# Head rows of the down projection: high and low activation parts stacked in one stationary operand, with a shared activation buffer and a two-step residual add

A Trainium2 kernel in raw Bass, reviewed for correctness before it was run.

## The reference

~~~python
import jax, jax.numpy as jnp
from jax import lax
import numpy as np
D_MODEL = 1024
BATCH = 1
SEQ = 2048
DEPTH = 1
DEC_BATCH = 8
DEC_SEQ = 4
PAST_LEN = 16384
PAGE_SIZE = 128
N_META = 16
D_MIX = D_MODEL
D_POOL = D_MIX // 2
D_REC = D_MIX - D_POOL
POOL_WINDOWS = (2, 4, 8, 16)
N_POOL_GROUPS = len(POOL_WINDOWS)
POOL_GROUP = D_POOL // N_POOL_GROUPS
POOL_BUF = max(POOL_WINDOWS) - 1
REC_HEAD_F = 128
N_REC_HEADS = D_REC // REC_HEAD_F
REC_HEAD_I = D_REC // N_REC_HEADS
REC_CHUNK = 64
D_FF = 2816
CONV_W = 3
D_IN = D_POOL + 4 * D_REC
EPS = 1e-6
kernel_name = 'hymba_pool_hgrn2_convffn_step'
def rmsnorm(x, g):
    xf = x.astype(jnp.float32)
    y = xf * lax.rsqrt(jnp.mean(xf * xf, axis=-1, keepdims=True) + EPS)
    return (y * g.astype(jnp.float32)).astype(x.dtype)
def pool_mix(u, prev, start, w_pool, scale):
    N, T, _ = u.shape
    uf = u.astype(jnp.float32)
    ext = jnp.concatenate([prev.astype(jnp.float32), uf], axis=1)
    c = jnp.concatenate([jnp.zeros((N, 1, D_POOL), jnp.float32), jnp.cumsum(ext, axis=1)], axis=1)
    pos = start + jnp.arange(T)
    P = POOL_BUF
    outs = []
    for gi, w in enumerate(POOL_WINDOWS):
        cs = c[:, :, gi * POOL_GROUP:(gi + 1) * POOL_GROUP]
        win_sum = cs[:, P + 1:P + 1 + T] - cs[:, P + 1 - w:P + 1 - w + T]
        cnt = jnp.minimum(pos + 1, w).astype(jnp.float32)
        outs.append(win_sum / cnt[None, :, None] - uf[:, :, gi * POOL_GROUP:(gi + 1) * POOL_GROUP])
    m = jnp.stack(outs, axis=2)
    y = jnp.einsum('ntgc,gcd->ntgd', m, w_pool.astype(jnp.float32)).reshape(N, T, D_POOL)
    y = y * scale.astype(jnp.float32)
    return y.astype(u.dtype), ext[:, -POOL_BUF:].astype(prev.dtype)
def gla_chunk(S, q, k, g, v):
    C = q.shape[2]
    G = jnp.cumsum(g, axis=2)
    causal = jnp.tril(jnp.ones((C, C), bool))
    diff = G[:, :, :, None, :] - G[:, :, None, :, :]
    decay = jnp.exp(jnp.where(causal[:, :, None], diff, -jnp.inf))
    A = jnp.einsum('nhtd,nhsd,nhtsd->nhts', q, k, decay)
    o = jnp.einsum('nhts,nhsv->nhtv', A, v) + jnp.einsum('nhtd,nhdv->nhtv', q * jnp.exp(G), S)
    G_last = G[:, :, -1:, :]
    S_new = jnp.exp(G_last[:, :, 0, :])[..., None] * S + jnp.einsum('nhsd,nhsv->nhdv', k * jnp.exp(G_last - G), v)
    return o, S_new
def hgrn2_mix(z, S0, lb, g_norm, lead):
    N, T, _ = z.shape
    zf = z.astype(jnp.float32)
    q, f, i, gate = jnp.split(zf, 4, axis=-1)
    q = jax.nn.silu(q) * REC_HEAD_F ** -0.5
    log_f = jnp.logaddexp(jnp.log(lb), jnp.log1p(-lb) + jax.nn.log_sigmoid(f))
    k = (1.0 - lb) * jax.nn.sigmoid(-f)
    heads = lambda a, d: a.reshape(N, T, N_REC_HEADS, d).transpose(0, 2, 1, 3)
    q, k, log_f = heads(q, REC_HEAD_F), heads(k, REC_HEAD_F), heads(log_f, REC_HEAD_F)
    v = heads(i, REC_HEAD_I)
    S = S0.astype(jnp.float32)
    o, S = gla_chunk(S, q[:, :, :lead], k[:, :, :lead], log_f[:, :, :lead], v[:, :, :lead])
    rest = T - lead
    if rest > 0:
        n_c = rest // REC_CHUNK
        blocks = lambda a: a[:, :, lead:].reshape(N, N_REC_HEADS, n_c, REC_CHUNK, a.shape[-1]).transpose(2, 0, 1, 3, 4)
        def step(S, xs):
            o_c, S = gla_chunk(S, *xs)
            return S, o_c
        S, o_rest = lax.scan(step, S, (blocks(q), blocks(k), blocks(log_f), blocks(v)))
        o_rest = o_rest.transpose(1, 2, 0, 3, 4).reshape(N, N_REC_HEADS, rest, REC_HEAD_I)
        o = jnp.concatenate([o, o_rest], axis=2)
    o = o.transpose(0, 2, 1, 3)
    o = o * lax.rsqrt(jnp.mean(o * o, axis=-1, keepdims=True) + EPS) * g_norm.astype(jnp.float32)
    o = o.reshape(N, T, D_REC) * jax.nn.silu(gate)
    return o.astype(z.dtype), S
def conv_ffn(h, prev, w_a, w_b, conv_w, conv_b, w_down):
    T = h.shape[1]
    a = h @ w_a
    b = h @ w_b
    ext = jnp.concatenate([prev.astype(a.dtype), a], axis=1)
    ac = conv_b + sum(conv_w[j] * ext[:, j:j + T] for j in range(CONV_W))
    y = (jax.nn.gelu(ac, approximate=False) * b) @ w_down
    return y, ext[:, -(CONV_W - 1):].astype(prev.dtype)
def trunk_layer(x, pool_prev, pool_start, S0, conv_prev, lead, n1, w_in, w_pool, pool_scale, lb, g_norm,
                w_out, n2, w_a, w_b, conv_w, conv_b, w_down):
    h = rmsnorm(x, n1)
    z = h @ w_in
    y_pool, pool_new = pool_mix(z[..., :D_POOL], pool_prev, pool_start, w_pool, pool_scale)
    y_rec, S_new = hgrn2_mix(z[..., D_POOL:], S0, lb, g_norm, lead)
    x = x + jnp.concatenate([y_pool, y_rec], axis=-1) @ w_out
    y_ffn, conv_new = conv_ffn(rmsnorm(x, n2), conv_prev, w_a, w_b, conv_w, conv_b, w_down)
    return x + y_ffn, pool_new, S_new, conv_new
def setup_inputs(seed: int = 0) -> dict:
    key = jax.random.key(seed)
    ks = jax.random.split(key, 21)
    nrm = lambda k, shape, s: jax.random.normal(k, shape, jnp.float32) * s
    return {
        'x_prompt': nrm(ks[0], (BATCH, SEQ, D_MODEL), 1.0),
        'x_sample': nrm(ks[1], (DEC_BATCH, DEC_SEQ, D_MODEL), 1.0),
        'state_pool': nrm(ks[2], (DEPTH, DEC_BATCH, POOL_BUF, D_POOL), 1.0),
        'state_rec': nrm(ks[3], (DEPTH, DEC_BATCH, N_REC_HEADS, REC_HEAD_F, REC_HEAD_I), 0.3),
        'state_conv': nrm(ks[4], (DEPTH, DEC_BATCH, CONV_W - 1, D_FF), 1.0),
        'meta_tokens': nrm(ks[5], (N_META, D_MODEL), 1.0),
        'norm1_g': 1.0 + nrm(ks[6], (DEPTH, D_MODEL), 0.02),
        'w_in': nrm(ks[7], (DEPTH, D_MODEL, D_IN), D_MODEL ** -0.5),
        'w_pool': nrm(ks[8], (DEPTH, N_POOL_GROUPS, POOL_GROUP, POOL_GROUP), POOL_GROUP ** -0.5),
        'pool_scale': 1.0 + nrm(ks[9], (DEPTH, D_POOL), 0.02),
        'lb_raw': nrm(ks[10], (DEPTH, D_REC), 0.1),
        'rec_norm_g': 1.0 + nrm(ks[11], (DEPTH, REC_HEAD_I), 0.02),
        'w_out': nrm(ks[12], (DEPTH, D_MIX, D_MODEL), D_MIX ** -0.5),
        'norm2_g': 1.0 + nrm(ks[13], (DEPTH, D_MODEL), 0.02),
        'w_a': nrm(ks[14], (DEPTH, D_MODEL, D_FF), D_MODEL ** -0.5),
        'w_b': nrm(ks[15], (DEPTH, D_MODEL, D_FF), D_MODEL ** -0.5),
        'conv_w': nrm(ks[16], (DEPTH, CONV_W, D_FF), CONV_W ** -0.5),
        'conv_b': nrm(ks[17], (DEPTH, D_FF), 0.01),
        'w_down': nrm(ks[18], (DEPTH, D_FF, D_MODEL), D_FF ** -0.5),
        'final_g': 1.0 + nrm(ks[19], (D_MODEL,), 0.02),
    }
def reference(x_prompt, x_sample, state_pool, state_rec, state_conv, meta_tokens, norm1_g, w_in, w_pool,
              pool_scale, lb_raw, rec_norm_g, w_out, norm2_g, w_a, w_b, conv_w, conv_b, w_down, final_g):
    lb_all = jnp.cumsum(jax.nn.softmax(lb_raw.astype(jnp.float32), axis=0), axis=0)
    lb_all = lb_all - lb_all[:1]
    B = x_prompt.shape[0]
    xp = jnp.concatenate([jnp.broadcast_to(meta_tokens[None].astype(x_prompt.dtype), (B, N_META, D_MODEL)), x_prompt], axis=1)
    xs = x_sample
    pool_p0 = jnp.zeros((B, POOL_BUF, D_POOL), state_pool.dtype)
    rec_p0 = jnp.zeros((B, N_REC_HEADS, REC_HEAD_F, REC_HEAD_I), jnp.float32)
    conv_p0 = jnp.zeros((B, CONV_W - 1, D_FF), state_conv.dtype)
    pool_p, rec_p, conv_p, pool_s, rec_s, conv_s = [], [], [], [], [], []
    for l in range(DEPTH):
        lp = (norm1_g[l], w_in[l], w_pool[l], pool_scale[l], lb_all[l], rec_norm_g[l], w_out[l], norm2_g[l],
              w_a[l], w_b[l], conv_w[l], conv_b[l], w_down[l])
        xp, pp, sp, cp = trunk_layer(xp, pool_p0, 0, rec_p0, conv_p0, N_META, *lp)
        xs, ps, ss, cs = trunk_layer(xs, state_pool[l], PAST_LEN, state_rec[l], state_conv[l], xs.shape[1], *lp)
        pool_p.append(pp); rec_p.append(sp.astype(state_rec.dtype)); conv_p.append(cp)
        pool_s.append(ps); rec_s.append(ss.astype(state_rec.dtype)); conv_s.append(cs)
    y_prompt = rmsnorm(xp, final_g)[:, N_META:]
    y_sample = rmsnorm(xs, final_g)
    return (y_prompt, y_sample, jnp.stack(pool_p), jnp.stack(rec_p), jnp.stack(conv_p),
            jnp.stack(pool_s), jnp.stack(rec_s), jnp.stack(conv_s))
_drawn_inputs = setup_inputs
def setup_inputs(seed=0):
    import zlib
    import numpy as np
    out = dict(_drawn_inputs(seed))
    spreads = {}
    factors = {'meta_tokens': 4.452,
     'pool_scale': 5.268,
     'rec_norm_g': 6.982,
     'norm2_g': 2.751,
     'conv_b': 8.0,
     'final_g': 2.843}
    for name, (base, spread) in spreads.items():
        noise = np.random.default_rng([zlib.crc32(name.encode()), seed]).standard_normal(out[name].shape)
        drawn = base * np.exp(spread * noise) if base else spread * noise
        out[name] = __import__('jax').numpy.asarray(drawn.astype(out[name].dtype))
    for name, factor in factors.items():
        out[name] = (out[name] * factor).astype(out[name].dtype)
    return out
~~~

## The kernel before

This version passed the check below.

Parts that the change does not touch are left out, as marked.

~~~python
from contextlib import ExitStack, contextmanager
import numpy as np
import concourse.bass as bass
from concourse import mybir
F32 = mybir.dt.float32
F32R = mybir.dt.float32r
ALU = mybir.AluOpType
ACT = mybir.ActivationFunctionType
P = 128
D_MODEL = 1024
SEQ = 2048
DEC_BATCH = 8
DEC_SEQ = 4
N_META = 16
D_POOL = 512
POOL_BUF = 15
HEADS = 4
D_FF = 2816
EPS = 1e-6
Q_SCALE = float(P) ** -0.5
WINDOWS = (2, 4, 8, 16)
SAMPLES = DEC_BATCH * DEC_SEQ
HEAD = N_META + SAMPLES
SEQS = 1 + DEC_BATCH
BLOCK = 512
BLOCKS = SEQ // BLOCK
TILES = BLOCK // P
WIDE = HEAD + BLOCK
CUT = HEAD + BLOCK // 2
FRONT, BACK = slice(0, CUT), slice(CUT, WIDE)
KD = D_MODEL // P
FT = D_FF // P
UNIT = 1024
UNITS = 96
U_F, U_Q, U_V, U_U, U_GATE, U_OUT, U_UP, U_DOWN = 0, 4, 8, 12, 16, 20, 28, 72
LEVELS = 7
HEAD_LEVELS = 4
EXT = POOL_BUF + N_META
NEXT_AT = 3
TOKEN_BANKS = ((0, 1), (2, 3), (4, 5), (6, 7))
FIRST_TOKEN_BANKS = ((2, 3), (1, 0), (5, 6), (7, 4))
FIRST_HALF_BANKS = (5, 6, 7, 4, 0)
CONV_OUT_BANKS = (3, 6, 7)
U_BEHIND = {0: 1, 2: 2, 4: 3}
POOLED_BEHIND = {0: 0, 1: 1, 3: 2, 10: 3}
GATE_BEHIND = ({5: 0, 7: 1, 8: 2, 10: 3}, {2: 1, 6: 2, 10: 3})
SILU_BEHIND = {10: 0, 11: 1, 12: 2, 13: 3}
PRODUCT_BEHIND = {12 + g: g for g in range(HEADS)}
LOW_BEHIND = ({13: (0,), 14: (1,), 15: (2, 3)}, {12 + g: (g,) for g in range(HEADS)})
AHEAD = [{TILES * (h - 1) - 2 + n: (h, (2 * n, 2 * n + 1)) for h in (2, 3) for n in range(4)}]
AHEAD.append({**AHEAD[0], **{3 * (h - 1) + n: (h, (3 * n, 3 * n + 1, 3 * n + 2)[:3 - n // 2]) for h in (1, 2) for n in range(3)}})
C_IDENT = 0
C_MASK = C_IDENT + P
C_RESET = C_MASK + (1 + LEVELS) * P
C_HMASK = C_RESET + WIDE
C_SEQ = C_HMASK + (1 + HEAD_LEVELS) * HEAD
C_COUNT = C_SEQ + SEQS
C_END = C_COUNT + len(WINDOWS) * N_META
# ... lines 59 to 85 left out
class Order:
# ... lines 87 to 93 left out
    @contextmanager
    def loop(self, lo, hi, marks):
        base, n = self.base, self.n
        with self.engine.Fori(lo, hi) as i:
# ... lines 98 to 101 left out
def trunk_step(nc, x_prompt, x_sample, state_pool, state_rec, state_conv, meta_tokens, vectors, w_in, w_pool,
               w_out, w_a, w_b, w_down, final_g, tables,
               y_prompt, y_sample, pool_prompt, rec_prompt, conv_prompt, pool_sample, rec_sample, conv_sample):
    with ExitStack() as ctx:
        def sb(name, shape, dt=F32):
            return ctx.enter_context(nc.sbuf_tensor(name, shape, dt))
        def sem(name):
            return ctx.enter_context(nc.semaphore(name))
        h_hi = sb("h_hi", [P, KD, WIDE], F32R)
        h_lo = sb("h_lo", [P, KD, WIDE], F32R)
        x_tok = sb("x_tok", [P, TILES + 1, D_MODEL])
        with nc.sbuf_tensor("w_raw", [P, 4, 2, UNIT], F32) as w_raw:
            pass
        w_both = sb("w_both", [P, 4, 2, UNIT], F32R)
        w_lo = w_both[:, :, 0, :]
        w_hi = w_both[:, :, 1, :]
        w_split = nc.dram_tensor("w_split", [UNITS, P, 2 * UNIT], F32, kind="Internal").ap()
        with nc.sbuf_tensor("pooled", [P, HEADS, WIDE], F32) as pooled:
            pass
        act_hi = sb("act_hi", [P, 2, WIDE], F32R)
        act_lo = sb("act_lo", [P, 2, WIDE], F32R)
        tab = sb("tab", [P, C_END])
        vec = sb("vec", [P, V_END])
        wp = sb("wp", [P, HEADS, P])
        state = sb("state", [P, HEADS, P])
        conv_hist = sb("conv_hist", [P, FT, 2])
        u_hist = sb("u_hist", [P, HEADS, POOL_BUF])
        norms = sb("norms", [P, 4, TILES + 1])
        sumsq, var, rstd, rtmp = (norms[:, i, :] for i in range(4))
        osumsq = sb("osumsq", [P, TILES + 1, HEADS])
        ovar = sb("ovar", [P, (TILES + 1) * HEADS])
        orstd = sb("orstd", [P, (TILES + 1) * HEADS])
        ortmp = sb("ortmp", [P, (TILES + 1) * HEADS])
        lb = sb("lb", [P, 4, HEADS])
        f_rest = lb[:, 3, :]
        o_junk = sb("o_junk", [P, P])
        g_end = sb("g_end", [P, HEADS, TILES])
        arena = sb("arena", [P, 24956])
        ps = ctx.enter_context(nc.psum_tensor("ps", [P, 8, 512], F32))
# ... lines 141 to 315 left out
        def _(sp):
# ... lines 317 to 344 left out
            def body(b):
# ... lines 346 to 372 left out
                for n in range(2):
                    cols = slice(n * 512, (n + 1) * 512)
                    for j in range(2):
# ... lines 376 to 378 left out
                        if (n, j) == (0, 1 if isinstance(b, int) else 0):
# ... lines 380 to 383 left out
                            for t in range(TILES):
                                sp.dma_start(x_next[:, t, :],
                                             x_prompt[bass.ds((b + 1) % BLOCKS * BLOCK + P * t, P), :]).then_inc(
                                                 x_next_loaded[t], 16)
                            sp.dma_start(fg, final_g.rearrange("(a d) -> a d", a=1).broadcast_to([P, D_MODEL])
# ... lines 389 to 392 left out
            def store_y(b):
                for t in range(TILES):
                    sp.wait_ge(out_ready, 4 * b + t + 1)
                    sp.dma_start(y_prompt[bass.ds(b * BLOCK + P * t, P), :], x_tok[:, t, :]).then_inc(y_stored[t], 16)
            def tables_and_states():
                sp.dma_start(tab[:, P:C_END], tables[:, P:C_END]).then_inc(tab_loaded, 16)
# ... lines 399 to 403 left out
            for t in range(TILES):
                sp.dma_start(x_tok[:, t, :], x_prompt[P * t:P * (t + 1), :]).then_inc(x_loaded[t], 16)
                if t == 0:
                    sp.dma_start(tab[:, 0:P], tables[:, 0:P]).then_inc(ident_loaded, 16)
                if t == 1:
                    sp.dma_start(x_tok[0:N_META, TILES, :], meta_tokens).then_inc(hx_loaded, 16)
                    sp.dma_start(x_tok[N_META:HEAD, TILES, :], x_sample).then_inc(hx_loaded, 16)
            body(0)
            for s in range(2, 4):
# ... lines 413 to 427 left out
        def _(pool):
            def units(j):
                for s in range(4):
                    pool.wait_ge(w_loaded[s], 16 * (j + 1))
                    nc.gpsimd.tensor_scalar(w_hi[:, s, :], w_raw[:, s, 0, :], 1.0, 1.0, ALU.mult, ALU.mult).then_inc(
                        w_hi_ready, 1)
                    pool.wait_ge(w_hi_ready, 4 * j + s + 1)
                    nc.gpsimd.tensor_tensor(w_lo[:, s, :], w_raw[:, s, 0, :], w_hi[:, s, :].bitcast(F32),
                                            ALU.subtract).then_inc(w_ready, 1)
            def ahead(b):
                for h in (1, 2, 3) if isinstance(b, int) else (2, 3):
# ... lines 439 to 450 left out
        def _(pe):
            def three(out, lhs, rhs, first, last):
                nc.tensor.matmul(out, lhs[0], rhs[0], start=first, stop=False)
                nc.tensor.matmul(out, lhs[1], rhs[0], start=False, stop=False)
# ... lines 455 to 478 left out
            MAIN = slice(HEAD, WIDE)
            def row_transposes(n, t, first_bank, bank_free):
                pe.wait_ge(xn_ready, n + t + 1)
                for half in range(2):
                    if t >= bank_free:
                        pe.wait_ge(t32_ready, 2 * (n + t - bank_free) + half + 1)
                    rows_turned(t, half, first_bank + half)
            def rows_turned(t, half, to):
                    for k in range(4):
                        last = nc.tensor.transpose(
# ... lines 489 to 498 left out
                w = wslot(s, KD)
                pieces = ((ps[:, front, 0:CUT], FRONT), (ps[:, back, HEAD:CUT], BACK))
                for k in range(KD):
                    for n, (lhs, rhs) in enumerate(((w[0], h_hi), (w[1], h_hi), (w[0], h_lo))):
                        for out, cols in pieces:
                            last = nc.tensor.matmul(out, lhs[:, k, :], rhs[:, k, cols], start=(k, n) == (0, 0),
                                                    stop=(k, n) == (KD - 1, 2))
                return last
            def feature_tile(b, u, banks):
                weights(b, u, u % 4, u // 4)
                if isinstance(banks, tuple):
                    last = features_wide(u % 4, *banks)
                else:
                    last = features(u % 4, ps[:, banks, :], MAIN)
                last.then_inc(unit_done, 1)
            def token_product(out, cols, k, kk, w):
                return three(out, (h_hi[:, k, cols], h_lo[:, k, cols]), (w[0][:, kk, :], w[1][:, kk, :]),
                             k == 0, k == KD - 1)
            def token_tiles(b, u0, banks, hbank, hd, units=range(4)):
                for i in units:
                    weights(b, u0 + i, (u0 + i) % 4, (u0 + i) // 4)
                    w = wslot((u0 + i) % 4, 2)
                    for kk in range(2):
                        for t in range(TILES + hd):
                            cols = main(t) if t < TILES else slice(0, HEAD)
                            out = ps[:, banks[t], :] if t < TILES else ps[0:HEAD, hbank, :]
                            last = token_product(out, cols, 2 * i + kk, kk, w)
                    last.then_inc(unit_done, 1)
            def token_rows(b, hd, t):
                pe.wait_ge(xn_ready, 8 * b + 4 + t + 1)
                for half in range(2):
                    rows_turned(t, half, (FIRST_TOKEN_BANKS if hd else TOKEN_BANKS)[t][half])
            def out_by_token(b):
                def product(half, t, i, slot):
                    for kk in range(2):
                        last = token_product(ps[:, TOKEN_BANKS[t][half], :], main(t), 2 * i + kk, kk, wslot(slot, 2))
                    return last
# ... lines 536 to 589 left out
            def first_out_and_norm():
# ... lines 591 to 596 left out
                for i in range(4):
                    weights(0, U_OUT + 4 + i, i, U_OUT // 4 + 1)
                    order = ((TILES, hx1_product), (0, x1_product), (1, x1_product))
                    for t, done in order if i else order[1:] + order[:1]:
                        if not i and t == TILES:
                            pe.wait_ge(x1_ready, 2)
                        last = product(t, i)
                        if i == 3:
                            last.then_inc(done, 1)
                for i in range(4):
# ... lines 607 to 611 left out
                    if i == 2:
                        pe.wait_ge(x1_ready, 4)
                        token_rows(0, 1, 0)
                    if i == 3:
# ... lines 616 to 618 left out
            def attention(b, hd):
# ... lines 620 to 638 left out
                def kd_transposed(i):
# ... lines 640 to 645 left out
                    if not (isinstance(n, int) and n < 2):
                        pe.wait_ge(s_ready, n - 1)
                    nc.tensor.transpose(ps[:, 5, 0:P], kd[:, h % 2, win(w)], ident).then_inc(kdt_done, 1)
                def outputs(i):
                    h, w, n = i // TILES, i % TILES, 16 * b + i
# ... lines 651 to 658 left out
                    if not (isinstance(n, int) and n < 1):
                        pe.wait_ge(s_ready, n)
                    nc.tensor.matmul(o, qe[:, h % 2, win(w)], state[:, h, :], start=False, stop=True).then_inc(o_done, 1)
                    pe.wait_ge(kdt_ready, n + (2 if i + 1 < HEADS * TILES else 1))
                    nc.tensor.matmul(ps[:, 5, P:2 * P], kd_tok[:, i % 2, :], v_tok[:, w, hc], start=True,
# ... lines 664 to 818 left out
            def up(b, hd):
                def first_pair():
# ... lines 821 to 829 left out
                    for m in range(4):
                        features(m, ps[:, 2 * (m % 2) + m // 2, BLOCK // 2:BLOCK], slice(HEAD + BLOCK // 2, WIDE)).then_inc(
                            unit_done, 1)
                def pair(j):
# ... lines 834 to 889 left out
                        pair(j)
            def conv_out_half(half):
                if half:
                    pe.wait_ge(conv_out_taken, 1)
                else:
                    pe.wait_ge(hb_taken, FT)
                    pe.wait_ge(act_ready, FT)
                for f in range(11 * half, 11 * half + 11):
                    last = nc.tensor.transpose(ps[0:16, CONV_OUT_BANKS[f % 11 // 4], win(f % 11 % 4)], conv_out[:, f, :], ident)
                last.then_inc(conv_out_t, 1)
            def down(b, hd):
                for n in range(2):
                    def ktile(i, kk, slot, wk, first, fin):
                        d = 2 * FT * b + FT * n + 2 * i + kk
                        pe.wait_ge(act_lo_ready, d + 1)
                        for t in range(TILES + hd):
                            if n and hd and first and t == 3:
                                pe.wait_ge(x2_ready, 8 * b + 2)
                            cols = main(t) if t < TILES else slice(0, HEAD)
                            out = ps[:, down_bank(n, t, hd), :] if t < TILES else ps[0:HEAD, down_bank(n, t, hd), :]
                            last = three(out, (act_hi[:, kk, cols], act_lo[:, kk, cols]),
                                         [w[:, slot, wk * 512:(wk + 1) * 512] for w in (w_hi, w_lo)], first, fin)
                        return last
                    def pair(i, slot, first):
                        weights(b, U_DOWN + 12 * n + i, slot, U_DOWN // 4 + 3 * n + i // 4)
                        ktile(i, 0, slot, 0, first, False).then_inc(act0_used, 1)
                        ktile(i, 1, slot, 1, False, False).then_inc(unit_done, 1)
                    if n and hd:
                        pe.wait_ge(conv_out_taken, 2)
                    if not n and hd:
                        pe.wait_ge(a_taken, FT)
                        pe.wait_ge(act_ready, FT - 1)
                        pe.wait_ge(hb_taken, FT - 1)
                    pair(0, 0, True)
                    if not n and hd:
                        for half in range(2):
                            pair(1 + half, 1 + half, False)
                            conv_out_half(half)
                    if n:
                        for i in range(1, NEXT_AT):
# ... lines 930 to 978 left out
        def _(act):
# ... lines 980 to 984 left out
            def head_square(n):
                act.wait_ge(squared, n)
                nc.scalar.activation(junk[0:HEAD, :], x_tok[0:HEAD, TILES, :], ACT.Square,
                                     accum_out=sumsq[0:HEAD, TILES:TILES + 1]).then_inc(hsquared, 1)
            def root_guess(v, out, ready, value, signal):
                act.wait_ge(ready, value)
                own.mark(nc.scalar.activation(out, v, ACT.Ln))
                own.settle()
# ... lines 993 to 1024 left out
            def head_recurrence(take_u):
                take_u(0)
                for h in range(HEADS):
                    act.wait_ge(hkdt_done, h + 1)
                    if h:
                        act.wait_ge(hs_done, h)
                    nc.scalar.copy(kd_tok[0:HEAD, 0, :], ps[0:HEAD, 5, 0:P]).then_inc(hkdt_ready, 1)
                    if h:
                        head_states_out(h - 1)
# ... lines 1034 to 1037 left out
                    act.wait_ge(hof_done, h + 1)
                    nc.scalar.copy(o_feat, ps[:, 4, 0:HEAD]).then_inc(hof_ready, 1)
                    act.wait_ge(ho_done, h + 1)
                    nc.scalar.copy(o_tok[0:HEAD, TILES, win(h)], ps[0:HEAD, 4, 0:P]).then_inc(ho_taken, 1)
                    act.wait_ge(ho_taken, h + 1)
                    if h:
                        act.wait_ge(ho_squared, h)
                    nc.scalar.activation(o_junk[0:HEAD, :], o_tok[0:HEAD, TILES, win(h)], ACT.Square,
                                         accum_out=osumsq[0:HEAD, TILES, h:h + 1]).then_inc(ho_squared, 1)
                    if h + 1 < HEADS:
                        take_u(h + 1)
                head_states_out(HEADS - 1)
            def body(b, hd):
# ... lines 1051 to 1134 left out
                def kd_tokens(i):
                    n = 16 * b + i
                    act.wait_ge(kdt_done, n + 1)
                    if not (isinstance(n, int) and n < 2):
                        act.wait_ge(su_done, n - 1)
                    nc.scalar.copy(kd_tok[:, i % 2, :], ps[:, 5, 0:P]).then_inc(kdt_ready, 1)
                kd_tokens(0)
                for i in range(HEADS * TILES):
# ... lines 1143 to 1145 left out
                    act.wait_ge(o_done, n + 1)
                    nc.scalar.copy(o_tok[:, w, win(h)], ps[:, 4, 0:P]).then_inc(o_taken, 1)
                    act.wait_ge(o_taken, n + 1)
                    if not (isinstance(n, int) and n == 0):
                        act.wait_ge(o_squared, n)
                    nc.scalar.activation(o_junk[:, :], o_tok[:, w, win(h)], ACT.Square,
                                         accum_out=osumsq[:, w, h:h + 1]).then_inc(o_squared, 1)
                    if not hd and i in U_BEHIND:
                        take_u(U_BEHIND[i])
# ... lines 1155 to 1173 left out
                for t in range(TILES):
                    act.wait_ge(yg_ready, 4 * b + t + 1)
                    nc.scalar.copy(h_hi[:, 4:8, main(t)], yg[:, t, :].rearrange("p (k n) -> p k n", k=4)).then_inc(
                        y_hi, 1)
                if hd:
# ... lines 1179 to 1186 left out
                def tile_square(t):
                    act.wait_ge(x1_ready, 4 + t + 1 if hd else 8 * b + 2 * (t + 1))
                    square(x_tok, t, 12 * b + 4 + t)
                tile_square(0)
# ... lines 1191 to 1202 left out
                nc.scalar.preload_act_table(ACT.Gelu)
                def up_take(j, r, early, ready, value):
                    ft = 2 * j + r
                    bias = vec[:, bass.ds(V_CONV_B + ft, 1)]
                    w2 = vec[:, bass.ds(V_CONV_W + 2 * FT + ft, 1)]
                    act.wait_ge(ready, value)
                    if not early:
                        act.wait_ge(act_ready, FT * b + ft - 1)
# ... lines 1211 to 1238 left out
                def head_gelu(m, r):
                    act.wait_ge(hconv_ready, m + 1)
                    nc.scalar.activation(hconv[:, r, :], hconv[:, r, :], ACT.Gelu).then_inc(hgelu_ready, 1)
                def up_tile(j, r, first):
                    up_take(j, r, first, unit_done, UNITS * b + U_UP + 4 * j + 2 * r + 1)
                    if hd:
# ... lines 1245 to 1260 left out
                    for i in range(3):
                        m = (4, 4, 3)[i] * P
                        at = (11 * half + 4 * i) * P
                        last = nc.scalar.copy(conv_rows[0:16, at:at + m], ps[0:16, CONV_OUT_BANKS[i], 0:m])
                    last.then_inc(conv_out_taken, 1)
                def split(n, i, kk, first):
                    u = UNITS * b + U_DOWN + 12 * n
                    if not first:
                        if kk == 0:
                            act.wait_ge(act0_used, 20 * b + 10 * n + i)
                        else:
                            act.wait_ge(unit_done, u + i)
                    elif n:
                        act.wait_ge(unit_done, u - 1 + kk)
                    elif kk == 0:
                        act.wait_ge(act_ready, FT * b + 20)
                        if hd:
                            act.wait_ge(hb_taken, 20)
                    lo = 0 if hd else HEAD
                    nc.scalar.copy(act_hi[:, kk, lo:WIDE],
                                   acts[:, bass.ds(2 * i + kk, 1), lo:WIDE].rearrange("p a b -> p (a b)")).then_inc(
                                       act_hi_ready, 1)
                def pair(n, i, first=False):
                    for kk in range(2):
                        split(n, i, kk, first)
                up_tiles()
                if not hd:
                    pair(0, 0, True)
                if hd:
                    pair(0, 1)
                    for half in range(2):
                        pair(0, 2 + half)
                        conv_out_rows(half)
                    act.wait_ge(conv_out_taken, 2)
                    act.dma_start(conv_sample.rearrange("n r f -> (n r) f"), conv_rows[0:16, :]).then_inc(
                        conv_out_taken, 16)
                with act.Fori(4 if hd else 1, 5) as i:
                    pair(0, i)
                act.wait_ge(act_ready, FT * (b + 1))
                if hd:
# ... lines 1301 to 1325 left out
                if hd:
                    act.wait_ge(hout_ready, 1)
                    act.dma_start(y_sample, x_tok[N_META:HEAD, TILES, :]).then_inc(hout_ready, 16)
            def scaled(t):
                nc.scalar.activation(xn[:, t % 2, :], x_tok[:, t, :], ACT.Copy, scale=rstd[:, t:t + 1]).then_inc(xn_ready, 1)
            nc.scalar.preload_act_table_set("natural_log_exp_and_others")
            act.wait_ge(sums_cleared, 2)
# ... lines 1333 to 1366 left out
            act.wait_ge(last_t, 1)
            nc.scalar.copy(last_rows[0:POOL_BUF, :], ps[0:POOL_BUF, 0, :]).then_inc(last_taken, 1)
            act.wait_ge(last_t, 2)
            for i in range(6):
# ... lines 1371 to 1378 left out
        def _(dve):
            own = Order(dve, dve_order)
            v = nc.vector
            def root(x, y, t, mean, ready, guess, gvalue, src, told=False):
                own.settle()
                v.tensor_scalar(x, src, mean, EPS, ALU.mult, ALU.add).then_inc(ready, 1)
                root_step(x, y, t, guess, gvalue, told)
            def root_step(x, y, t, guess, gvalue, told=False):
# ... lines 1387 to 1398 left out
            def scaled(n, x, t):
                if t >= 2:
                    dve.wait_ge(xt_done, 2 * (n + t - 1))
                v.tensor_scalar(xn[:, t % 2, :], x[:, t, :], rstd[:, t:t + 1], None, ALU.mult).then_inc(xn_ready, 1)
            def rows(n, w, x, t, bank0, ahead=True):
                banks = bank0 if isinstance(bank0, tuple) else (bank0, bank0 + 1)
                for half in range(2):
# ... lines 1406 to 1414 left out
                for half in range(2):
                    dve.wait_ge(h_hi_ready, 2 * (n + t) + half + 1)
                    v.tensor_tensor(h_lo[:, 4 * half:4 * half + 4, main(t)],
                                    t32[:, half, :].rearrange("p (k n) -> p k n", k=4),
                                    h_hi[:, 4 * half:4 * half + 4, main(t)].bitcast(F32),
                                    ALU.subtract).then_inc(h_ready, 1)
            def first_rows(n, w, t, banks):
                for half in range(2):
# ... lines 1423 to 1679 left out
            def head_attention():
                dve.wait_ge(v_taken, 4)
                for h in range(HEADS):
# ... lines 1683 to 1695 left out
                    v.tensor_reduce(ha_t[0:HEAD, :], ha_all[0:HEAD, :].rearrange("p (l t) -> p t l", t=HEAD),
                                    mybir.AxisListType.X, ALU.add).then_inc(hat_ready, 1)
                    if h + 1 < HEADS:
                        head_exponents(h + 1)
# ... lines 1700 to 1743 left out
            def attention(b, hd):
                def masked(i):
# ... lines 1746 to 1752 left out
                    if hd:
                        if n:
                            dve.wait_ge(o_done, n)
                        v.tensor_tensor(a_sum, a_all[:, 0:4 * P], a_all[:, 4 * P:8 * P], ALU.add).then_inc(at_ready, 1)
                        return
                    own.mark(v.tensor_tensor(a_all[:, 0:4 * P], a_all[:, 0:4 * P], a_all[:, 4 * P:8 * P], ALU.add))
                    own.settle()
                    dve.wait_ge(o_done, n - 1 if i else n)
                    v.tensor_tensor(a_two[:, i % 2, :], a_all[:, 0:2 * P], a_all[:, 2 * P:4 * P], ALU.add).then_inc(
                        at_ready, 1)
                masked(0)
                for i in range(HEADS * TILES):
# ... lines 1765 to 1770 left out
                    v.scalar_tensor_tensor(out=state[:, h, :], in0=state[:, h, :], scalar=g_end[:, h, w:w + 1],
                                           in1=ps[:, 5, P:2 * P], op0=ALU.mult, op1=ALU.add).then_inc(s_ready, 1)
                    for g in LOW_BEHIND[hd].get(i, ()):
                        pool_low(b, hd, g)
# ... lines 1775 to 1780 left out
            def mixer_output(b, hd):
# ... lines 1782 to 1795 left out
                def gated(t):
                    dve.wait_ge(yt_done, 4 * b + t + 1)
                    v.scalar_tensor_tensor(out=yg[:, t, :].rearrange("p (k n) -> p k n", k=4),
                                           in0=ps[:, y_bank(t, hd), :].rearrange("p (k n) -> p k n", k=4), scalar=gcol,
                                           in1=gate_t[:, :, main(t)], op0=ALU.mult, op1=ALU.mult).then_inc(yg_ready, 1)
                gated(0)
                for t in range(TILES):
# ... lines 1803 to 1805 left out
                    v.tensor_tensor(h_lo[:, 4:8, main(t)], yg[:, t, :].rearrange("p (k n) -> p k n", k=4),
                                    h_hi[:, 4:8, main(t)].bitcast(F32), ALU.subtract).then_inc(y_taken, 1)
                if hd:
                    hy = hyg.rearrange("p (k n) -> p k n", k=4)
                    dve.wait_ge(hxt_done, 2)
                    v.scalar_tensor_tensor(out=hy, in0=ps[:, 5, 0:4 * HEAD].rearrange("p (k n) -> p k n", k=4), scalar=gcol,
                                           in1=gate_t[:, :, 0:HEAD], op0=ALU.mult, op1=ALU.mult).then_inc(hyg_ready, 1)
                    dve.wait_ge(hh_hi_ready, 2)
                    v.tensor_tensor(h_lo[:, 4:8, 0:HEAD], hy, h_hi[:, 4:8, 0:HEAD].bitcast(F32), ALU.subtract).then_inc(
                        hh_ready, 1)
            def half_residual(b, hd, n, unit, ready, hready):
                c = slice(n * 512, (n + 1) * 512)
                if ready is x1_ready and n == 0:
                    for t in range(TILES):
                        dve.wait_ge(x_loaded[t], 16 * (b + 1))
                dve.wait_ge(unit_done, UNITS * b + unit)
                def to(t):
                    return bank(n, t) if ready is x1_ready else down_bank(n, t, hd)
                for t in range(TILES):
                    v.tensor_tensor(x_tok[:, t, c], x_tok[:, t, c], ps[:, to(t), :], ALU.add).then_inc(ready, 1)
                    if hd and t == 0:
                        v.tensor_tensor(x_tok[0:HEAD, TILES, c], x_tok[0:HEAD, TILES, c],
                                        ps[0:HEAD, to(TILES), :], ALU.add).then_inc(hready, 1)
            def up(b, hd):
                if hd:
                    own.mark(v.memset(ha_ext[:, :, :], 0.0))
                    dve.wait_ge(conv_in_t, 1)
                    own.mark(v.tensor_copy(conv_in[:, :, :], ps[:, 7, 0:FT * 16].rearrange("p (f n) -> p f n", f=FT)))
                    own.settle()
                def tile(j, r, first, last=False):
                    ft = 2 * j + r
                    n = FT * b + ft
                    w0 = vec[:, bass.ds(V_CONV_W + ft, 1)]
                    w1 = vec[:, bass.ds(V_CONV_W + FT + ft, 1)]
                    if hd:
                        hae = ha_ext[:, r, :].rearrange("p (n t) -> p n t", n=SEQS)
                        hcv = hconv[:, r, :].rearrange("p (n t) -> p n t", n=SEQS)
                        v.tensor_copy(hae[:, 1:SEQS, 0:2],
                                      conv_in[:, bass.ds(ft, 1), :].rearrange("p a (n r) -> p (a n) r", r=2)).then_inc(
                                          hist_ready, 1)
                        dve.wait_ge(hist_ready, n + 1)
# ... lines 1847 to 1853 left out
                        v.scalar_tensor_tensor(out=hcv, in0=hae[:, :, 0:N_META], scalar=w0, in1=hcv,
                                               op0=ALU.mult, op1=ALU.add).then_inc(hconv_ready, 1)
                    ae, cv = a_ext[:, r, :], conv[:, r, :]
                    own.mark(v.tensor_copy(ae[:, 0:2], conv_hist[:, bass.ds(ft, 1), :].rearrange("p a b -> p (a b)")))
# ... lines 1858 to 1862 left out
                    v.scalar_tensor_tensor(out=cv, in0=ae[:, 0:BLOCK], scalar=w0, in1=cv, op0=ALU.mult,
                                           op1=ALU.add).then_inc(conv_ready, 1)
                    v.tensor_copy(conv_hist[:, bass.ds(ft, 1), :].rearrange("p a b -> p (a b)"),
                                  ae[:, BLOCK:BLOCK + 2])
# ... lines 1867 to 1875 left out
                            acts[:, bass.ds(ft, 1), N_META:HEAD].rearrange("p a (n t) -> p (a n) t", t=DEC_SEQ),
                            hcv[:, 1:SEQS, 0:DEC_SEQ],
                            ps[:, front, N_META:HEAD].rearrange("p (n t) -> p n t", t=DEC_SEQ),
                            ALU.mult).then_inc(hb_taken, 1)
                    dve.wait_ge(gelu_ready, n + 1)
                    for piece, cols in up_main(first, r, 1) if hd else [(ps[:, 2 + r, :], slice(0, BLOCK))]:
                        end = v.tensor_tensor(
                            like(acts[:, bass.ds(ft, 1), HEAD + cols.start:HEAD + cols.stop].rearrange("p a b -> p (a b)"),
                                 piece), like(gelu[:, r, cols], piece), piece, ALU.mult)
                    end.then_inc(act_ready, 1)
                for r in range(2):
                    tile(0, r, True)
                with own.loop(1, FT // 2 - 1, 2 * (4 if hd else 2)) as j:
                    for r in range(2):
                        tile(j, r, False)
                tile(FT // 2 - 1, 0, False)
                tile(FT // 2 - 1, 1, False, True)
            def down_low(b, hd, n, i):
                lo = 0 if hd else HEAD
                for kk in range(2):
                    dve.wait_ge(act_hi_ready, 2 * FT * b + FT * n + 2 * i + kk + 1)
                    v.tensor_tensor(act_lo[:, kk, lo:WIDE],
                                    acts[:, bass.ds(2 * i + kk, 1), lo:WIDE].rearrange("p a b -> p (a b)"),
                                    act_hi[:, kk, lo:WIDE].bitcast(F32), ALU.subtract).then_inc(act_lo_ready, 1)
            def down(b, hd):
                first = 8 * b + 8
                def pair(n, i):
                    down_low(b, hd, n, i)
                with dve.Fori(1, FT // 2) as i:
                    pair(0, i)
                dve.wait_ge(squared, 12 * b + 12)
                own.settle()
                v.tensor_scalar(var[:, :], sumsq[:, :], 1.0 / D_MODEL, EPS, ALU.mult, ALU.add).then_inc(var_ready, 1)
                pair(1, 0)
                half_residual(b, hd, 0, U_DOWN + 12, x2_ready, hx2_ready)
                root_step(var[:, :], rstd[:, :], rtmp[:, :], guess_ready, 2 * b + 2)
                pair(1, 1)
                scaled(first, x_next, 0)
                scaled(first, x_next, 1)
                for i in range(2, NEXT_AT + 1):
                    pair(1, i)
                for t in range(TILES):
# ... lines 1918 to 1939 left out
                for h in range(1 if hd else 2):
                    operands(b, h)
                if hd:
                    head_clear()
                    head_exponents(0)
                    pool_states()
                    head_operands(0)
                    head_attention()
                    dve.wait_ge(pooled_ready, HEADS)
                attention(b, hd)
                mixer_output(b, hd)
                residual_and_norm(b, hd)
                up(b, hd)
                down(b, hd)
                final_norm(b, hd)
            v.memset(sumsq[:, :], 1.0).then_inc(sums_cleared, 1)
            v.memset(osumsq[:, :, :], 1.0).then_inc(sums_cleared, 1)
            dve.wait_ge(sums_cleared, 2)
            dve.wait_ge(setup_t, 1)
            own.mark(v.tensor_copy(vec[:, :], ps[:, 7, 0:V_END]))
            own.settle()
            raw = vec[:, V_LB:V_LB + HEADS]
            own.mark(v.tensor_copy(lb[:, 3, :], raw))
            own.settle()
            v.tensor_tensor(lb[:, 0, :], raw, lb[:, 3, :], ALU.subtract).then_inc(vec_ready, 1)
            first_norm()
            dve.wait_ge(tab_loaded, 16)
            body(0, 1)
            with own.loop(1, BLOCKS, 122) as b:
                body(b, 0)
def kernel(x_prompt, x_sample, state_pool, state_rec, state_conv, meta_tokens, norm1_g, w_in, w_pool, pool_scale,
           lb_raw, rec_norm_g, w_out, norm2_g, w_a, w_b, conv_w, conv_b, w_down, final_g):
    import concourse.bacc as bacc
    from concourse.bass_utils import run_bass_kernel_spmd as run
    given = {
        "x_prompt": x_prompt[0], "x_sample": np.reshape(x_sample, (SAMPLES, D_MODEL)), "state_pool": state_pool[0],
        "state_rec": state_rec[0], "state_conv": state_conv[0], "meta_tokens": meta_tokens,
# ... lines 1977 to 1988 left out
    aps = [nc.dram_tensor(name, a.shape, F32, kind="ExternalInput").ap() for name, a in arrays.items()]
    aps += [nc.dram_tensor(f"out_{name}", shape, F32, kind="ExternalOutput").ap() for name, shape in outs.items()]
# ... lines 1991 to 1996 left out
~~~

## The change

The 48 head rows (meta tokens and samples) of the down projection used three matmuls per contraction tile, as the main rows do. The change places the high and low parts of the head activations 64 columns apart in one buffer, so a single 112-column stationary operand carries both. Two matmuls, one against each part of the weights, then do the work of three. The high sums land on PSUM partitions 0 to 47 and the low sums on 64 to 111, and the vector engine adds both into the residual.

~~~diff
--- before.py
+++ after.py
@@ -33,8 +33,9 @@
 UNIT = 1024
 UNITS = 96
 U_F, U_Q, U_V, U_U, U_GATE, U_OUT, U_UP, U_DOWN = 0, 4, 8, 12, 16, 20, 28, 72
 LEVELS = 7
+HEAD_SLOT = 64
 HEAD_LEVELS = 4
 EXT = POOL_BUF + N_META
 NEXT_AT = 3
 TOKEN_BANKS = ((0, 1), (2, 3), (4, 5), (6, 7))
@@ -117,10 +118,12 @@
         w_hi = w_both[:, :, 1, :]
         w_split = nc.dram_tensor("w_split", [UNITS, P, 2 * UNIT], F32, kind="Internal").ap()
         with nc.sbuf_tensor("pooled", [P, HEADS, WIDE], F32) as pooled:
             pass
-        act_hi = sb("act_hi", [P, 2, WIDE], F32R)
-        act_lo = sb("act_lo", [P, 2, WIDE], F32R)
+        act_both = sb("act_both", [P, 2, BLOCK + HEAD_SLOT + WIDE], F32R)
+        act_hi, act_hi_head, act_lo = (act_both[:, :, 0:BLOCK], act_both[:, :, BLOCK:BLOCK + HEAD],
+                                       act_both[:, :, BLOCK + HEAD_SLOT:])
+        act_head = act_both[:, :, BLOCK:BLOCK + HEAD_SLOT + HEAD]
         tab = sb("tab", [P, C_END])
         vec = sb("vec", [P, V_END])
         wp = sb("wp", [P, HEADS, P])
         state = sb("state", [P, HEADS, P])
@@ -513,8 +516,11 @@
                 last.then_inc(unit_done, 1)
             def token_product(out, cols, k, kk, w):
                 return three(out, (h_hi[:, k, cols], h_lo[:, k, cols]), (w[0][:, kk, :], w[1][:, kk, :]),
                              k == 0, k == KD - 1)
+            def head_product(out, both, w, first, last):
+                nc.tensor.matmul(out, both, w[0], start=first, stop=False)
+                return nc.tensor.matmul(out, both, w[1], start=False, stop=last)
             def token_tiles(b, u0, banks, hbank, hd, units=range(4)):
                 for i in units:
                     weights(b, u0 + i, (u0 + i) % 4, (u0 + i) // 4)
                     w = wslot((u0 + i) % 4, 2)
@@ -904,12 +910,15 @@
                         pe.wait_ge(act_lo_ready, d + 1)
                         for t in range(TILES + hd):
                             if n and hd and first and t == 3:
                                 pe.wait_ge(x2_ready, 8 * b + 2)
-                            cols = main(t) if t < TILES else slice(0, HEAD)
-                            out = ps[:, down_bank(n, t, hd), :] if t < TILES else ps[0:HEAD, down_bank(n, t, hd), :]
-                            last = three(out, (act_hi[:, kk, cols], act_lo[:, kk, cols]),
-                                         [w[:, slot, wk * 512:(wk + 1) * 512] for w in (w_hi, w_lo)], first, fin)
+                            rows = [w[:, slot, wk * 512:(wk + 1) * 512] for w in (w_hi, w_lo)]
+                            if t == TILES:
+                                last = head_product(ps[0:HEAD_SLOT + HEAD, down_bank(n, t, hd), :], act_head[:, kk, :], rows,
+                                                    first, fin)
+                            else:
+                                last = three(ps[:, down_bank(n, t, hd), :], (act_hi[:, kk, win(t)], act_lo[:, kk, main(t)]),
+                                             rows, first, fin)
                         return last
                     def pair(i, slot, first):
                         weights(b, U_DOWN + 12 * n + i, slot, U_DOWN // 4 + 3 * n + i // 4)
                         ktile(i, 0, slot, 0, first, False).then_inc(act0_used, 1)
@@ -1275,12 +1284,12 @@
                     elif kk == 0:
                         act.wait_ge(act_ready, FT * b + 20)
                         if hd:
                             act.wait_ge(hb_taken, 20)
-                    lo = 0 if hd else HEAD
-                    nc.scalar.copy(act_hi[:, kk, lo:WIDE],
-                                   acts[:, bass.ds(2 * i + kk, 1), lo:WIDE].rearrange("p a b -> p (a b)")).then_inc(
-                                       act_hi_ready, 1)
+                    tile = acts[:, bass.ds(2 * i + kk, 1), :].rearrange("p a b -> p (a b)")
+                    if hd:
+                        nc.scalar.copy(act_hi_head[:, kk, :], tile[:, 0:HEAD])
+                    nc.scalar.copy(act_hi[:, kk, :], tile[:, HEAD:WIDE]).then_inc(act_hi_ready, 1)
                 def pair(n, i, first=False):
                     for kk in range(2):
                         split(n, i, kk, first)
                 up_tiles()
@@ -1823,10 +1832,15 @@
                     return bank(n, t) if ready is x1_ready else down_bank(n, t, hd)
                 for t in range(TILES):
                     v.tensor_tensor(x_tok[:, t, c], x_tok[:, t, c], ps[:, to(t), :], ALU.add).then_inc(ready, 1)
                     if hd and t == 0:
-                        v.tensor_tensor(x_tok[0:HEAD, TILES, c], x_tok[0:HEAD, TILES, c],
-                                        ps[0:HEAD, to(TILES), :], ALU.add).then_inc(hready, 1)
+                        x = x_tok[0:HEAD, TILES, c]
+                        if ready is x1_ready:
+                            v.tensor_tensor(x, x, ps[0:HEAD, to(TILES), :], ALU.add).then_inc(hready, 1)
+                            continue
+                        own.mark(v.tensor_tensor(x, x, ps[0:HEAD, to(TILES), :], ALU.add))
+                        own.settle()
+                        v.tensor_tensor(x, x, ps[HEAD_SLOT:HEAD_SLOT + HEAD, to(TILES), :], ALU.add).then_inc(hready, 1)
             def up(b, hd):
                 if hd:
                     own.mark(v.memset(ha_ext[:, :, :], 0.0))
                     dve.wait_ge(conv_in_t, 1)
@@ -1890,14 +1904,16 @@
                         tile(j, r, False)
                 tile(FT // 2 - 1, 0, False)
                 tile(FT // 2 - 1, 1, False, True)
             def down_low(b, hd, n, i):
-                lo = 0 if hd else HEAD
                 for kk in range(2):
                     dve.wait_ge(act_hi_ready, 2 * FT * b + FT * n + 2 * i + kk + 1)
-                    v.tensor_tensor(act_lo[:, kk, lo:WIDE],
-                                    acts[:, bass.ds(2 * i + kk, 1), lo:WIDE].rearrange("p a b -> p (a b)"),
-                                    act_hi[:, kk, lo:WIDE].bitcast(F32), ALU.subtract).then_inc(act_lo_ready, 1)
+                    tile = acts[:, bass.ds(2 * i + kk, 1), :].rearrange("p a b -> p (a b)")
+                    if hd:
+                        v.tensor_tensor(act_lo[:, kk, 0:HEAD], tile[:, 0:HEAD], act_hi_head[:, kk, :].bitcast(F32),
+                                        ALU.subtract)
+                    v.tensor_tensor(act_lo[:, kk, HEAD:WIDE], tile[:, HEAD:WIDE], act_hi[:, kk, :].bitcast(F32),
+                                    ALU.subtract).then_inc(act_lo_ready, 1)
             def down(b, hd):
                 first = 8 * b + 8
                 def pair(n, i):
                     down_low(b, hd, n, i)
@@ -1954,8 +1970,11 @@
                 final_norm(b, hd)
             v.memset(sumsq[:, :], 1.0).then_inc(sums_cleared, 1)
             v.memset(osumsq[:, :, :], 1.0).then_inc(sums_cleared, 1)
             dve.wait_ge(sums_cleared, 2)
+            for kk in range(2):
+                v.tensor_scalar(act_both[:, kk, BLOCK + HEAD:BLOCK + HEAD_SLOT].rearrange("p (a b) -> p a b", a=4),
+                                osumsq[:, 0:4, :], 0.0, None, ALU.mult)
             dve.wait_ge(setup_t, 1)
             own.mark(v.tensor_copy(vec[:, :], ps[:, 7, 0:V_END]))
             own.settle()
             raw = vec[:, V_LB:V_LB + HEADS]
~~~

## The check

The check is the build for the chip, then a run in the instruction-level simulator with its race detector on. The run must end, and the outputs must be finite and agree with the reference within bounds. The ways it can end:

A. it passes
B. a data race: two accesses to the same memory (SBUF, PSUM or DRAM) that nothing orders, a PSUM bank conflict among them
C. a semaphore race: a wait that different increments can meet, or an increment or clear that is not ordered with a wait and can change what the wait sees
D. deadlock or hang: instructions wait on each other for ever, whether the build finds the cycle, the simulator stops, or the run times out
E. NaN or inf turns up in an output or on the way
F. wrong values: finite, but they differ from the reference by more than the check allows
G. a read of memory that was never written or still holds another tile's data, or an access out of bounds
H. the build refuses the kernel: no space, an operand or instruction that the hardware rules do not allow, or a check of the builder such as low-precision accumulation
I. the chip stops the program with an error

## The review, before the run

**Layout.** `act_both` has 512 + 64 + 560 = 1136 columns per `kk`. `act_hi` is 0:512, `act_hi_head` 512:560, the gap 560:576, and `act_lo` 576:1136. `act_head` is 512:624, which is 112 columns: high head rows, 16 gap columns, then `act_lo[0:48]`. `act_hi` is now indexed with `win(t)` and `act_lo` still with `main(t)`; both match their origins.

**Space.** The buffer grows from 8960 to 9088 bytes per partition. The visible allocations total about 212,000 of about 212,800 bytes, so 128 more should fit. It still covers all of `pooled`, which shares its start.

**Gap columns: the place of least trust.** Setup zeroes them, but `pooled` shares the bytes. Floats 560..575 are `pooled[:, 1, 0:16]`, and 1696..1711 are `pooled[:, 3, 16:32]`. Block 0 can therefore replace the zeros before `down`.
- Each stationary column produces only its own output partition, so the gap reaches only partitions 48..63. Neither DVE add reads those.
- The bytes hold zeros or finite pooled values, so they are neither unwritten nor NaN.
- `dve.wait_ge(pooled_ready, HEADS)` puts the pooled writes before DVE's later work, and PE waits on `act_lo_ready` from DVE.
- The zeroing precedes `first_norm()` in DVE order, and pooled values depend on that result.
- Blocks 1 to 3 issue no head product.

**Zeroing instruction.** It reads `osumsq` after `dve.wait_ge(sums_cleared, 2)`. ACT's first accumulation there comes much later, behind DVE results. Input and output are both [P, 4, 4], and the output is F32R like every other writer of `act_both`.

**Ready counts.** `split` issues an extra head copy without an increment, then the main copy with one `act_hi_ready`. In-order completion covers the pair, as with the three `conv_rows` copies behind one increment. `down_low` follows the same pattern, so `act_hi_ready` and `act_lo_ready` still rise once per `kk`.

**Reuse.** `act0_used` and `unit_done` hang on `last`, which for `hd` is the second head matmul. ACT cannot overwrite `act_hi_head` before PE has read it. DVE's rewrite of `act_lo` follows ACT through `act_hi_ready`.

**PSUM.** The head group now covers partitions 0..111, so its start clears all four quadrants of its bank. The up tiles and row transposes use all 128 partitions, and the `conv_out` transposes use partitions 0:16. Each would already have overlapped the old 48-row head group, so no neighbour can be hiding above row 48. The `first` and `fin` flags open and close one group.

**Bank release.** `half_residual` runs t=0, the two head adds, then t=1. PE's `pe.wait_ge(x2_ready, 8 * b + 2)` needs t=1, which follows the second head read. `hready` still increments once, now on the second add, so its waiters see the full sum.

**Same-engine dependency.** The second add reads what the first wrote; `own.mark` and `own.settle` separate them. The marks occur only when `hd` is set, so the declared 122 marks of the block loop are unaffected. The x1 path adds no marks.

**Partitions.** The second add takes PSUM from partition 64 and SBUF from partition 0. The Trainium skill's VectorE page limits differing start partitions for two SBUF inputs; here one input is in PSUM. Forty-eight rows starting at 64 stay within the 128 partitions.

**Numerics.** The rows sum to hi·w_hi + hi·w_lo + lo·w_hi + lo·w_lo. That is the old three products plus a tiny fourth.

**Names.** The local `tile`, `rows` and `x` shadow nothing needed in their functions. Slicing `tile` after the rearrange merges a size-one dimension and is sound with a register offset.

Residual doubt lies in the omitted allocations and in any omitted use of `act_hi` with the old columns.

A 86%, B 4%, C 1%, D 1%, E 1%, F 2%, G 2%, H 3%, I 0%

Forecast: A

## The result

The version read memory that it had not written, or went out of bounds.

~~~text
RuntimeError: Attempt to read data for sbuf tensor act_both (id: 12) accessed memory that's potentially conflicting with
  - pooled (line 120, 
~~~

## The repair

A later version passed the same check. Against the failing version:

~~~diff
--- before.py
+++ after.py
@@ -1836,18 +1836,21 @@
                         x = x_tok[0:HEAD, TILES, c]
                         if ready is x1_ready:
                             v.tensor_tensor(x, x, ps[0:HEAD, to(TILES), :], ALU.add).then_inc(hready, 1)
                             continue
                         own.mark(v.tensor_tensor(x, x, ps[0:HEAD, to(TILES), :], ALU.add))
                         own.settle()
                         v.tensor_tensor(x, x, ps[HEAD_SLOT:HEAD_SLOT + HEAD, to(TILES), :], ALU.add).then_inc(hready, 1)
             def up(b, hd):
                 if hd:
+                    for kk in range(2):
+                        v.tensor_scalar(act_both[:, kk, BLOCK + HEAD:BLOCK + HEAD_SLOT].rearrange("p (a b) -> p a b", a=4),
+                                        osumsq[:, 0:4, :], 0.0, None, ALU.mult)
                     own.mark(v.memset(ha_ext[:, :, :], 0.0))
                     dve.wait_ge(conv_in_t, 1)
                     own.mark(v.tensor_copy(conv_in[:, :, :], ps[:, 7, 0:FT * 16].rearrange("p (f n) -> p f n", f=FT)))
                     own.settle()
                 def tile(j, r, first, last=False):
                     ft = 2 * j + r
                     n = FT * b + ft
                     w0 = vec[:, bass.ds(V_CONV_W + ft, 1)]
                     w1 = vec[:, bass.ds(V_CONV_W + FT + ft, 1)]
@@ -1965,21 +1968,18 @@
                 attention(b, hd)
                 mixer_output(b, hd)
                 residual_and_norm(b, hd)
                 up(b, hd)
                 down(b, hd)
                 final_norm(b, hd)
             v.memset(sumsq[:, :], 1.0).then_inc(sums_cleared, 1)
             v.memset(osumsq[:, :, :], 1.0).then_inc(sums_cleared, 1)
             dve.wait_ge(sums_cleared, 2)
-            for kk in range(2):
-                v.tensor_scalar(act_both[:, kk, BLOCK + HEAD:BLOCK + HEAD_SLOT].rearrange("p (a b) -> p a b", a=4),
-                                osumsq[:, 0:4, :], 0.0, None, ALU.mult)
             dve.wait_ge(setup_t, 1)
             own.mark(v.tensor_copy(vec[:, :], ps[:, 7, 0:V_END]))
             own.settle()
             raw = vec[:, V_LB:V_LB + HEADS]
             own.mark(v.tensor_copy(lb[:, 3, :], raw))
             own.settle()
             v.tensor_tensor(lb[:, 0, :], raw, lb[:, 3, :], ALU.subtract).then_inc(vec_ready, 1)
             first_norm()
             dve.wait_ge(tab_loaded, 16)
~~~

## Which parts matter

Each of these was run through the same check:

- only the part of the repair at lines 1845 to 1845 (from `own.mark(v.memset(ha_ext[:, :, :], 0.0))`) of the failing version: passed the check
- only the part of the repair at lines 1974 to 1976 (from `for kk in range(2):`) of the failing version: read memory that it had not written, or went out of bounds, as before

## Why

The fault is a read of bytes that another tensor wrote last.

`with nc.sbuf_tensor("pooled", [P, HEADS, WIDE], F32) as pooled:` closes at once with `pass`. The next allocation, `act_both`, therefore starts on the same bytes. Line 120, which the message gives for `pooled`, is that allocation in the failing version.

The change adds `act_head = act_both[:, :, BLOCK:BLOCK + HEAD_SLOT + HEAD]`, columns 512 to 623 of each `kk`.
- Columns 512:560 are `act_hi_head`, which `split` rewrites for every tile.
- Columns 576:624 are the head part of `act_lo`, which `down_low` rewrites for every tile.
- Columns 560:576 are a gap. Only the two `v.tensor_scalar(act_both[:, kk, BLOCK + HEAD:BLOCK + HEAD_SLOT]...)` instructions at setup write it through `act_both`.

One `kk` takes 1136 floats per partition. The gap is floats 560..575 for `kk = 0` and 1696..1711 for `kk = 1`. One head of `pooled` takes 560 floats. So the gap lies on `pooled[:, 1, 0:16]` and `pooled[:, 3, 16:32]`.

The order of events in block 0 is this:
1. DVE zeroes the gap at setup, before `first_norm()` and `body(0, 1)`.
2. The pooling of block 0 writes `pooled` over it; DVE waits for that with `dve.wait_ge(pooled_ready, HEADS)`.
3. `up` and `down` follow. ACT and DVE refill the high and low head columns but never the gap.
4. PE runs `head_product(..., act_head[:, kk, :], ...)` and loads all 112 columns. Thirty-two four-byte words per partition in all, 16 per `kk`, still belong to `pooled`, and the simulator refuses the read.

The version before had the same overlap and passed. Its `ktile` read only `act_hi[:, kk, cols]` and `act_lo[:, kk, cols]` as activations, all freshly written by `split` and `down_low`.

The repair puts the zeroing at the top of `up` under `if hd:`. In DVE order that comes after `attention`, `mixer_output` and `residual_and_norm`, so after the pooled writes of block 0. It comes before the `act_lo` writes whose `act_lo_ready` PE awaits, so PE sees it. Once is enough: blocks 1 to 3 have `hd = 0` and issue no head product.

The runs of parts decide which half matters. Inserting the zeroing in `up` alone passed. Removing the setup zeroing alone failed as before. The removal only drops writes that are overwritten before any use.

The insertion really removes the stale read: the operand now holds zeros that `act_both` wrote. It does not change the results that are used, because the stale columns feed only output partitions 48..63. The two adds read `ps[0:HEAD, ...]` and `ps[HEAD_SLOT:HEAD_SLOT + HEAD, ...]`, which are 0..47 and 64..111.

The message is cut off. It names neither the reading instruction nor the bytes, and the lines that write `pooled` are left out. That the gap is the place follows from the insertion-only run, since it writes nothing but those 32 columns.

## On a chip

Probably only the checker objects: the leftover values of `pooled` would reach only PSUM partitions 48..63, which neither residual add reads. This rests on the kernel's code and on the Trainium skill's TensorE page, which gives a matmul as `lhsT.T @ rhs`, so each stationary column makes its own output row; no chip run is shown.

## The review in hindsight

The review found the exact bytes and the order: "Block 0 can therefore replace the zeros before `down`." It also named the gap as the place of least trust. The step that fell short, though true as stated, is "The bytes hold zeros or finite pooled values, so they are neither unwritten nor NaN."

That tested the read for unwritten and non-finite data only. It did not ask whether bytes last written through another tensor may be read at all. `pooled` and `act_both` are two separate `nc.sbuf_tensor` allocations on one address, and the simulator refuses this matmul's read of bytes that still belong to an earlier tensor. The review's own sentences allowed the last write of the gap to be through `pooled`, with the read through `act_head`, and such a read is case G.

The argument that neither add reads partitions 48..63 was sound, but it bears on wrong values. It does not excuse the read of the stationary operand itself. G was given 2%.

## What to carry to other kernels

When an operand is widened to span padding, list every column it reads, find the last write to each, and check that it went through the same tensor. If the buffer shares bytes with another tensor, zeros written at setup last only until that other tensor is written; put the zeroing after that use and before the read, and check that something orders it with both. Padding in a matmul operand must still be validly written even if its results are discarded, because the simulator judges the read and not the use of its result.
